# A change to a kernel

A Trainium2 kernel in Tile. Each change is traced through the code before it is run; then its result is given, and at the end why.

## The inputs

From the reference program:

~~~python
D_MODEL = 1024
BATCH = 1
SEQ = 1024
DEPTH = 1
GRID_W = 64
Q_BLOCK = 128
ROPE_THETA = 10000.0
EPS = 1e-6
H_A = 8
QK_NOPE = 64
QK_ROPE = 32
V_DIM_A = 64
Q_LORA = 256
KV_LORA = 128
H_B = 8
KV_B = 2
HD_B = 64
D_FF = 4 * D_MODEL
PLE_DIM = 256
IN_SPLITS = [Q_LORA, KV_LORA + QK_ROPE, H_B * HD_B, KV_B * HD_B, KV_B * HD_B, D_MODEL, D_MODEL]
D_IN = sum(IN_SPLITS)
kernel_name = "hybrid_mla_axial_gqa_gated_block"
_drawn_inputs = setup_inputs
def setup_inputs(seed: int = 0) -> dict:
    key = jax.random.key(seed)
    ks = jax.random.split(key, 24)
    f32 = jnp.float32
    def w(k, shape, fan_in):
        return jax.random.normal(k, shape, f32) * (fan_in ** -0.5)
    def gain(k, shape):
        return 1.0 + 0.05 * jax.random.normal(k, shape, f32)
    L = DEPTH
    return {
        "x": jax.random.normal(ks[0], (BATCH, SEQ, D_MODEL), f32),
        "p": jax.random.normal(ks[1], (DEPTH, BATCH, SEQ, PLE_DIM), f32),
        "g_mix": gain(ks[2], (L, D_MODEL)),
        "w_in": w(ks[3], (L, D_MODEL, D_IN), D_MODEL),
        "g_qa": gain(ks[4], (L, Q_LORA)),
        "w_qb": w(ks[5], (L, Q_LORA, H_A * (QK_NOPE + QK_ROPE)), Q_LORA),
        "g_kva": gain(ks[6], (L, KV_LORA)),
        "w_kvb": w(ks[7], (L, KV_LORA, H_A * (QK_NOPE + V_DIM_A)), KV_LORA),
        "g_qn": gain(ks[8], (L, HD_B)),
        "g_kn": gain(ks[9], (L, HD_B)),
        "w_oa": w(ks[10], (L, H_A * V_DIM_A, D_MODEL), H_A * V_DIM_A),
        "w_ob": w(ks[11], (L, H_B * HD_B, D_MODEL), H_B * HD_B),
        "w_o": w(ks[12], (L, D_MODEL, D_MODEL), D_MODEL),
        "g_mlp": gain(ks[13], (L, D_MODEL)),
        "w_up": w(ks[14], (L, D_MODEL, D_FF), D_MODEL),
        "w_down": w(ks[15], (L, D_FF, D_MODEL), D_FF),
        "g_ple": gain(ks[16], (L, D_MODEL)),
        "w_ple_gate": w(ks[17], (L, D_MODEL, D_MODEL), D_MODEL),
        "w_ple": w(ks[18], (L, PLE_DIM, D_MODEL), PLE_DIM),
        "g_final": gain(ks[19], (D_MODEL,)),
    }
def setup_inputs(seed=0):
    import zlib
    import numpy as np
    out = dict(_drawn_inputs(seed))
    spreads = {}
    factors = {'g_mix': 8.0,
     'g_qa': 8.0,
     'g_kva': 8.0,
     'g_qn': 8.0,
     'g_kn': 8.0,
     'g_ple': 200.0,
     'g_mlp': 5.852,
     'p': 3.418,
     'w_ple_gate': 4.874,
     'w_ple': 3.408}
    for name, (base, spread) in spreads.items():
        noise = np.random.default_rng([zlib.crc32(name.encode()), seed]).standard_normal(out[name].shape)
        drawn = base * np.exp(spread * noise) if base else spread * noise
        out[name] = __import__('jax').numpy.asarray(drawn.astype(out[name].dtype))
    for name, factor in factors.items():
        out[name] = (out[name] * factor).astype(out[name].dtype)
    return out
~~~

## The kernel

This version passes the check below. Parts that the changes do not touch are left out, as marked.

~~~python
from contextlib import ExitStack
import numpy as np
import concourse.bass as bass
from concourse import mybir
from concourse.masks import make_identity
from concourse._compat import with_exitstack
F32 = mybir.dt.float32
F32R = mybir.dt.float32r
BF16 = mybir.dt.bfloat16
F16 = mybir.dt.float16
U32 = mybir.dt.uint32
AF = mybir.ActivationFunctionType
ALU = mybir.AluOpType
AX = mybir.AxisListType
PSUM = bass.MemoryType.PSUM
P = 128
S = 1024
D = 1024
NS = S // P
# ... lines 20 to 26 stand in the diff
NPT = 3
REV = 1
STF = 1
# ... lines 30 to 43 stand in the diff
LE = [1, 1, 0, 1]
# ... lines 45 to 51 stand in the diff
HA, NOPE, ROPE, DVA = 8, 64, 32, 64
QKA = NOPE + ROPE
QL, KVL = 256, 128
HB, KVB, HDB = 8, 2, 64
DFF = 4096
PLE = 256
C_KV = QL
C_QB = QL + KVL + ROPE
C_KB = C_QB + HB * HDB
C_GATE = C_KB + 2 * KVB * HDB
SCALE_A = -float(QKA) ** -0.5
SCALE_B = -float(HDB) ** -0.5
@with_exitstack
def hybrid_block_kernel(ctx: ExitStack, tc, x, p, g_mix, w_in, g_qa, w_qb, g_kva, w_kvb, g_qn, g_kn,
                        w_oa, w_ob, w_o, g_mlp, w_up, w_down, g_ple, w_ple_gate, w_ple, g_final,
# ... lines 67 to 70 left out
    w_in, w_qb, w_kvb, w_oa, w_ob, w_o = w_in[0], w_qb[0], w_kvb[0], w_oa[0], w_ob[0], w_o[0]
    w_up, w_down, w_ple_gate, w_ple = w_up[0], w_down[0], w_ple_gate[0], w_ple[0]
    cpool = ctx.enter_context(tc.tile_pool(name="cpool", bufs=1))
    wpool = ctx.enter_context(tc.tile_pool(name="wpool", bufs=2))
    bpool = ctx.enter_context(tc.tile_pool(name="bpool", bufs=8))
    tp = ctx.enter_context(tc.tile_pool(name="tp", bufs=2))
    pstack = ctx.enter_context(ExitStack())
    def psum_pools(name, na, nb):
        pstack.close()
        return [pstack.enter_context(tc.tile_pool(name=f"ps{x}{name}", bufs=n, space=PSUM, reuse_waits="tile"))
                for x, n in (("A", na), ("B", nb))]
    psA, psB = psum_pools("z", 2, 4)
    def sub(o, a, b):
        dve.tensor_tensor(o, a, b.bitcast(F32), ALU.subtract)
    def big(name, shape, dt=F32R):
        return bpool.tile(shape, dt, tag="big", name=name)
    def bank(name):
        return psB.tile([P, 512], F32, tag="b1", name=name)
    def bank2(name):
        t = psA.tile([P, 2, 512], F32, tag="b2", name=name)
        return t.rearrange("p a b -> p (a b)")
    def raw_tile(name, shape):
        return wpool.tile(shape, F32, tag="raw", name=f"raw_{name}")
    def load_split(name, src, shape, pool_=None, tag="w", eng=dve):
        q = wpool if pool_ is None else pool_
        raw = raw_tile(name, shape)
        for dst, s in src(raw):
            nc.sync.dma_start(dst, s)
        hi = q.tile(shape, F32R, tag=tag + "H", name=f"hi_{name}")
        act.copy(hi, raw)
        lo = q.tile(shape, F32R, tag=tag + "L", name=f"lo_{name}")
        eng.tensor_tensor(lo, raw, hi.bitcast(F32), ALU.subtract)
        return hi, lo
    def w_tile(name, w, r0, nr, c0, ncol, **kw):
        def src(raw):
            return [(raw, w[r0:r0 + nr * P, c0:c0 + ncol].rearrange("(k p) c -> p k c", p=P))]
        return load_split(name, src, [P, nr, ncol], **kw)
    def mm3(ps, pairs):
        n = len(pairs)
        for i, (ah, al, bh, bl) in enumerate(pairs):
            pe.matmul(ps, ah, bh, start=(i == 0), stop=False)
            pe.matmul(ps, ah, bl, start=False, stop=False)
            pe.matmul(ps, al, bh, start=False, stop=(i == n - 1))
    ident = cpool.tile([P, P], F32, name="ident")
    make_identity(nc, ident)
    mhalf = cpool.tile([P, 8], F32, name="mhalf")
# ... lines 117 to 123 stand in the diff
    kpe_rows = cpool.tile([P, NS, ROPE], F32, name="kpe_rows")
    sums = cpool.tile([P, HA + HB, NS], F32, name="sums")
    gmax = cpool.tile([P, 2], F32, name="gmax")
    back = cpool.tile([P, 6], F32, name="back")
    gates_d = tc.dram_tile([16, P, S], F32, name="gates_d")
    rs_d = tc.dram_tile([8, 2, 2, 512], F32, name="rs_d")
    o_d = tc.dram_tile([4, 2, P, 512], F32, name="o_d")
    vstack = ctx.enter_context(ExitStack())
    vp = vstack.enter_context(tc.tile_pool(name="vp", bufs=1, reuse_waits="tile"))
    Vb = vp.tile([P, NS, KVB, HDB * 2], F16, name="Vb")
    zstack = ctx.enter_context(ExitStack())
    zp = zstack.enter_context(tc.tile_pool(name="zp", bufs=2, reuse_waits="tile"))
    gqa_b = zp.tile([P, QL], F32, name="gqa_b", bufs=1)
    gkva_b = zp.tile([P, KVL], F32, name="gkva_b", bufs=1)
    gqn_b = zp.tile([P, HDB], F32, name="gqn_b", bufs=1)
    gkn_b = zp.tile([P, HDB], F32, name="gkn_b", bufs=1)
    cosb = zp.tile([P, NS, HDB], F32, name="cosb", bufs=1)
    sinb = zp.tile([P, NS, HDB], F32, name="sinb", bufs=1)
    def gain(q, name, src):
        t = q.tile([P, D], F32, tag="gain", name=name, bufs=1)
# ... lines 144 to 153 left out
        act.activation(scratch, src, AF.Square, accum_out=ssq)
# ... lines 155 to 162 left out
    def norm_cols(name, xn, dh, dl, c0, pair=True):
# ... lines 164 to 172 left out
    def rope_b(name, rows, g, s, nh):
        w = nh * HDB
        r3 = rows.rearrange("p (h c) -> p h c", h=nh)
        sq = zp.tile([P, 512], F32, tag="ra", name=f"sq_{name}", bufs=1)
        act.activation(sq[:, :w], rows, AF.Square)
        ssq = tp.tile([P, 8], F32, tag="hss", name=f"hs_{name}")
        dve.reduce_sum(ssq[:, :nh], sq[:, :w].rearrange("p (h c) -> p h c", h=nh), axis=AX.X)
        r = rstd(name, ssq[:, :nh], nh, HDB)
        dve.tensor_tensor(r3, r3, r[:, :nh].unsqueeze(2).broadcast_to([P, nh, HDB]), ALU.mult)
        dve.tensor_tensor(r3, r3, g.unsqueeze(1).broadcast_to([P, nh, HDB]), ALU.mult)
        t1 = zp.tile([P, 512], F32, tag="rc", name=f"t1_{name}", bufs=1)
        dve.tensor_tensor(t1[:, :w].rearrange("p (h c) -> p h c", h=nh), r3,
                          cosb[:, s].unsqueeze(1).broadcast_to([P, nh, HDB]), ALU.mult)
        t2 = zp.tile([P, 512], F32, tag="rb", name=f"t2_{name}", bufs=1)
        q5 = rows.rearrange("p (h a t c) -> p h a t c", h=nh, a=2, t=2)
        t5 = t2[:, :w].rearrange("p (h a t c) -> p h a t c", h=nh, a=2, t=2)
        sb = sinb[:, s].rearrange("p (a t c) -> p a t c", a=2, t=2)
        for a in range(2):
            dve.tensor_tensor(t5[:, :, a], q5[:, :, a, ::-1, :],
                              sb[:, a].unsqueeze(1).broadcast_to([P, nh, 2, 16]), ALU.mult)
        pool.tensor_tensor(rows, t1[:, :w], t2[:, :w], ALU.add)
    def rope_a(name, dst, src, s, nh):
        t1 = tp.tile([P, 4, 32], F32, tag="rd", name=f"a1_{name}", bufs=1)
        t2 = tp.tile([P, 4, 32], F32, tag="re", name=f"a2_{name}", bufs=1)
        s4 = src.rearrange("p h (t c) -> p h t c", t=2)
        cb = cosa[:, s].unsqueeze(1).broadcast_to([P, nh, 2, 16])
        sb = sina[:, s].unsqueeze(1).broadcast_to([P, nh, 2, 16])
        dve.tensor_tensor(t1[:, :nh].rearrange("p h (t c) -> p h t c", t=2), s4, cb, ALU.mult)
# ... lines 201 to 222 stand in the diff
    hH = [big(f"hH{h}", [P, NK, 512]) for h in range(2)]
    hL = [big(f"hL{h}", [P, NK, 512]) for h in range(2)]
    za = big("za", [P, NS, NA], F32)
    def row_mm(name, s, ws, ncol):
        ps = bank(f"z_{name}_{s}")
        h, sl = s // 4, slice((s % 4) * P, (s % 4 + 1) * P)
        mm3(ps[:, :ncol], [(hH[h][:, k, sl], hL[h][:, k, sl]) + ws(k) for k in range(NK)])
        return ps
    def quad(name, w, c0, **kw):
        t = [w_tile(f"{name}_{j}", w, 4 * P * j, 4, c0, 256, **kw) for j in range(2)]
        return lambda k: (t[k // 4][0][:, k % 4], t[k // 4][1][:, k % 4])
    def chunk_a(s):
        act.copy(za[:, s], row_mm("a", s, lambda k: (aH[:, k], aL[:, k]), NA)[:, :NA])
    gmix_b = None
    for s in range(NS):
        xt = zp.tile([P, D], F32, tag="xs", name=f"x{s}", bufs=3)
        nc.sync.dma_start(xt, x[s * P:(s + 1) * P, :])
        if s == 0:
            gmix_b = gain(zp, "gmix_b", g_mix)
        junk = zp.tile([P, D], BF16, tag="junk", name=f"junk{s}", bufs=1)
        norm_rows(f"mix{s}", xt, xt, junk, gmix_b)
        norm_cols(f"mix{s}", xt, hH[s // 4], hL[s // 4], (s % 4) * P, pair=s > 0)
        for u in range(2 * s, 2 * s + 2) if s < 2 else ():
            ks = slice(2 * u, 2 * u + 2)
            raw = zp.tile([P, 2, NA], F32, tag=("zH", "zL")[u % 2], name=f"raw_a{u}")
            nc.sync.dma_start(raw, w_in[2 * u * P:(2 * u + 2) * P, 0:NA].rearrange("(k p) c -> p k c", p=P))
            act.copy(aH[:, ks], raw)
            (dve if u < 2 else pool).tensor_tensor(aL[:, ks], raw, aH[:, ks].bitcast(F32), ALU.subtract)
        if s > 0:
            chunk_a(s - 1)
    for t, src in ((gqa_b, g_qa), (gkva_b, g_kva), (gqn_b, g_qn), (gkn_b, g_kn)):
        nc.sync.dma_start(t, src.broadcast_to(list(t.shape)))
    for t, src in ((cosa, cos_a), (sina, sin_a), (cosb, cos_b), (sinb, sin_b)):
        nc.sync.dma_start(t, src)
    dve.tensor_scalar(gqn_b, gqn_b, SCALE_B, None, op0=ALU.mult)
# ... lines 258 to 280 stand in the diff
    ckvH, ckvL = ckv[:, 0], ckv[:, 1]
    kb_rows = zp.tile([P, NS, KVB * HDB], F32, tag="gain", name="kb_rows", bufs=1)
    kv_k = ckv[:, 2].rearrange("p (a b) -> p a b", a=4)
    cq = big("cq", [P, 4, S])
    qb_rows = big("qb_rows", [P, NS, HB * HDB], F32)
    def lat_rows(s):
        rope_a(f"kpe{s}", kpe_rows[:, s:s + 1], za[:, s, C_KV + KVL:NA].unsqueeze(1), s, 1)
        for nm, c0, w, g in (("cq", 0, QL, gqa_b), ("ck", C_KV, KVL, gkva_b)):
            v = za[:, s, c0:c0 + w]
            junk = zp.tile([P, D], BF16, tag="junk", name=f"junk{nm}{s}", bufs=1)
            r = row_rstd(f"{nm}{s}", v, junk[:, :w], w)
            dve.scalar_tensor_tensor(v, v, r[:, 0:1], g, op0=ALU.mult, op1=ALU.mult)
    def lat_cols(s):
        pt = bank(f"ct{s}")
        for k in range(3):
            pe.transpose(pt[:, k * P:(k + 1) * P], za[:, s, k * P:(k + 1) * P], ident)
        v = pt[:, :256].rearrange("p (k s) -> p k s", k=2)
        sl = slice(s * P, (s + 1) * P)
        act.copy(cq[:, 0:2, sl], v)
# ... lines 300 to 321 stand in the diff
        for i in range(4):
            pe.transpose(pt[:, i * P:(i + 1) * P], kb_rows[:, 4 * h + i], ident)
        sl = slice(512 * h, 512 * (h + 1))
        for v in range(KVB):
            a, b = slice(64 * v, 64 * v + 64), slice(64 - 64 * v, 128 - 64 * v)
            act.copy(Kb[a, 2 * v, sl], pt[a])
            act.copy(Kb[b, 2 * v, sl], pt[a])
            sub(Kb[a, 2 * v + 1, sl], pt[a], Kb[a, 2 * v, sl])
            sub(Kb[b, 2 * v + 1, sl], pt[a], Kb[a, 2 * v, sl])
    qa_rows, Va, kvw = [None, None], [None, None], [None, None]
    qbw = [None, None]
    def prep_qa(g, s, **kw):
        if s == 0:
            qa_rows[g] = big(f"qa_rows{g}", [P, NS, 4, QKA], F32)
            qbw[g] = w_tile(f"qb_{g}", w_qb, 0, 2, 384 * g, 384, **kw)
        wh, wl = qbw[g]
        ps = bank(f"qa{g}_{s}")
        sl = slice(s * P, (s + 1) * P)
        mm3(ps[:, :384], [(cq[:, k, sl], cq[:, 2 + k, sl], wh[:, k], wl[:, k]) for k in range(2)])
        yield
# ... lines 342 to 366 stand in the diff
        sl = slice(s * P, (s + 1) * P)
        mm3(v, [(ckvH[:, sl], ckvL[:, sl], vh, vl)])
        yield
        act.copy(Va[g][:, s, :, 0:64], v)
        dve.tensor_tensor(Va[g][:, s, :, 64:128], v, Va[g][:, s, :, 0:64], ALU.subtract)
    def gate(d, h, q, tag, bufs):
        wh, wl = w_tile(f"g{d}_{h}", w_in, 0, NK, C_GATE + d * P, P)
        ps = bank(f"gt{d}_{h}")
        mm3(ps, [(wh[:, k], wl[:, k], hH[h][:, k], hL[h][:, k]) for k in range(NK)])
# ... lines 376 to 389 stand in the diff
            next(t, None)
    zstack.close()
    psA, psB = psum_pools("a", SA, 8 - 2 * SA - AVB)
    psV = pstack.enter_context(tc.tile_pool(name="psV", bufs=AVB, space=PSUM, reuse_waits="tile")) if AVB else psB
    QT = KT = None
    with tc.tile_pool(name="ap", bufs=2, reuse_waits="tile") as ap:
        def prep_qb(j, h):
            pt = bank(f"qbt{j}_{h}")
            for i in range(4):
                pe.transpose(pt[:, i * P:(i + 1) * P], qb_rows[:, 4 * h + i, 128 * j:128 * (j + 1)], ident)
            yield
            sl = slice(512 * h, 512 * (h + 1))
            for v in range(2):
                a, b = slice(64 * v, 64 * v + 64), slice(64 - 64 * v, 128 - 64 * v)
                slot = 2 * (j % 2) + v
                act.copy(QT[a, slot, sl], pt[a])
                sub(QT[b, slot, sl], pt[a], QT[a, slot, sl])
        def prep_kpe(h):
            nonlocal KT
            if h == 0:
                KT = big("KT", [P, 4, S])
            pt = bank(f"kpt{h}")
            for i in range(4):
                pe.transpose(pt[:ROPE, i * P:(i + 1) * P], kpe_rows[:, 4 * h + i], ident)
            yield
            sl = slice(512 * h, 512 * (h + 1))
            kp = ap.tile([ROPE, 512], F32R, tag="ot", name=f"kp{h}", bufs=OT)
            act.copy(kp, pt[:ROPE])
            for j in range(2):
                act.copy(KT[NOPE:QKA, 2 * j, sl], pt[:ROPE])
                sub(KT[NOPE:QKA, 2 * j + 1, sl], pt[:ROPE], kp)
        def prep_qT(hd, h):
            w = 2 * (hd % 2)
            sl = slice(512 * h, 512 * (h + 1))
            pt = bank(f"qat{hd}_{h}")
            for i in range(4):
                pe.transpose(pt[:QKA, i * P:(i + 1) * P], qa_rows[hd // 4][:, 4 * h + i, hd % 4], ident)
            yield
            act.mul(QT[:QKA, w, sl], pt[:QKA], SCALE_A)
# ... lines 429 to 442 stand in the diff
                if hd < HB:
                    q = QT[:, 2 * ((hd // 2) % 2) + hd % 2, sl]
                    kv = hd // (HB // KVB)
                    pe.matmul(ps[:, ks], q, Kb[:, 2 * kv, ks], start=True, stop=False)
                    pe.matmul(ps[:, ks], q, Kb[:, 2 * kv + 1, ks], start=False, stop=True)
                else:
                    w = 2 * (hd % 2)
                    mm3(ps[:, ks], [(QT[:QKA, w, sl], QT[:QKA, w + 1, sl], KT[:QKA, w, ks], KT[:QKA, w + 1, ks])])
        def values(hd, kt):
            if hd < HB:
                return Vb[:, kt, hd // (HB // KVB)]
            return Va[(hd - HB) // 4][:, kt, (hd - HB) % 4]
        def softmax_tile(g, i):
            hd, qt = g // 2, 4 * (g % 2) + i
            ps = bank2(f"s{hd}_{qt}")
            scores(hd, ps, slice(qt * P, (qt + 1) * P))
            mx = ap.tile([P, 1], F32, tag="mx", name=f"mx{hd}_{qt}", bufs=4)
            e = ap.tile([P, S], F32, tag="P", name=f"p{hd}_{qt}", bufs=EB)
# ... lines 461 to 470 left out
            yield
            hl = ap.tile([P, 2, S], F16, tag="hl", name=f"hl{hd}_{qt}", bufs=HB_)
            if SPLIT:
                act.copy(hl[:, 0, :HX], e[:, :HX])
                dve.tensor_copy(hl[:, 0, HX:], e[:, HX:])
                pool.tensor_tensor(hl[:, 1, :LX], e[:, :LX], hl[:, 0, :LX], ALU.subtract)
                dve.tensor_tensor(hl[:, 1, LX:], e[:, LX:], hl[:, 0, LX:], ALU.subtract)
            else:
                if HE[(4 * g + i) % len(HE)]:
                    act.copy(hl[:, 0], e)
                else:
                    dve.tensor_copy(hl[:, 0], e)
                (pool if LE[(4 * g + i) % len(LE)] else dve).tensor_tensor(hl[:, 1], e, hl[:, 0], ALU.subtract)
            yield
            unit = 2 * g + i // 2
            while unit >= used[0] + NPT:
                yield
            filled.append(4 * g + i)
# ... lines 489 to 496 stand in the diff
            pe.transpose(pt[:8, :P], rs, ident)
            rt = ap.tile([8, P], F32, tag="rt", name=f"rt{e}_{h}", bufs=1)
            act.copy(rt, pt[:8, :P])
            nc.sync.dma_start(rs_d[e, h].rearrange("a (b c) -> (a b) c", c=P), rt)
        osp = [None, None]
        o_pair = {}
        def split_o(e, h):
            n, i = e // 4, e % 4
            if osp[n] is None:
                osp[n] = (big(f"oH{n}", [P, 4, S]), big(f"oL{n}", [P, 4, S]))
            sl = slice(512 * h, 512 * (h + 1))
            if e < 4:
                o = ap.tile([P, 512], F32, tag="oa", bufs=OA, name=f"oa{e}_{h}")
                nc.sync.dma_start(o, o_d[e, h])
            else:
                o = o_pair[e][:, sl]
            bc = ap.tile([P, 512], F32, tag="oa", name=f"bc{e}_{h}", bufs=OA)
            nc.sync.dma_start(bc, rs_d[e, h].unsqueeze(1).broadcast_to([2, 64, 512]))
            (dve if e == 7 else pool).tensor_tensor(o, o, bc, ALU.mult)
            yield
            oh, ol = osp[n]
            u = back[:, e // 2:e // 2 + 1] if e < 4 else back[:, e - 2:e - 1]
            act.mul(oh[:, i, sl], o, u)
            dve.scalar_tensor_tensor(ol[:, i, sl], o, u, oh[:, i, sl].bitcast(F32), op0=ALU.mult, op1=ALU.subtract)
        def finish_group(g, half, av):
            hd, h = g // 2, g % 2
            e = hd // 2
            yield
            t = ap.tile([P, 256], F32, tag="ot", name=f"ot_{g}_{half}", bufs=OT)
            if e not in o_pair:
                o_pair[e] = wpool.tile([P, S], F32, tag=("wH", "wL")[e % 2], name=f"o{e}")
            row = 64 * (hd % 2)
            a, b = slice(row, row + 64), slice(64 - row, 128 - row)
            c0 = 512 * h + 256 * half
            act.copy(t[a], av[b, :256])
            dve.tensor_tensor(o_pair[e][a, c0:c0 + 256], av[a, :256], t[a], ALU.add)
# ... lines 533 to 554 stand in the diff
            next(task)
            later.append(task)
        def settle():
            new = []
            for t in later[::-1] if REV else later:
                if next(t, True) is not True:
                    new.append(t)
            later[:] = new[::-1] if REV else new
        def step(n):
            if n < 4 * NG:
# ... lines 565 to 584 stand in the diff
            hd = g // 2
            av = None
            nf = len(fill[g])
            for t in range(2 * NS):
                half, kt = t // NS, t % NS
                if kt == 0:
                    av = psV.tile([P, 256], F32, tag="av", name=f"av{g}_{half}") if AVB else bank(f"av{g}_{half}")
                old, later[:] = list(later), []
                if not STF:
                    later[:] = old
                    settle()
# ... lines 596 to 607 stand in the diff
                    pe.matmul(av[:, :256], values(hd, kt), PT[(2 * g + half) % NPT][:, n, kt],
                              start=(kt + n == 0), stop=(kt + n == NS))
                if kt == NS - 1:
                    used[0] += 1
# ... lines 612 to 656 stand in the diff
        gmlp_b = gain(op, "gmlp_b", g_mlp)
        for h in range(2):
            for n in range(4):
                cs = slice(256 * n, 256 * (n + 1))
                ws = quad(f"wo{h}_{n}", w_o, 256 * n, **({"pool_": op, "tag": "z"} if n % 2 else {}))
                for s in range(4):
                    xr = op.tile([P, 256], F32, tag="xr", name=f"xr{h}_{n}_{s}", bufs=4)
                    r0 = (4 * h + s) * P
                    nc.sync.dma_start(xr, x[r0:r0 + P, cs])
                    ps = bank(f"wo{h}_{n}_{s}")
                    sl = slice(s * P, (s + 1) * P)
                    mm3(ps[:, :256], [(mH[h][:, k, sl], mL[h][:, k, sl]) + ws(k) for k in range(NK)])
                    dve.tensor_tensor(X[h][:, s, cs], ps[:, :256], xr, ALU.add)
            h2H.append(big(f"h2H{h}", [P, NK, 512]))
            h2L.append(big(f"h2L{h}", [P, NK, 512]))
            for s in range(4):
                xn = op.tile([P, D], F32, tag="xn", name=f"xn2_{h}_{s}")
                norm_rows(f"mlp{h}_{s}", X[h][:, s], xn, xn, gmlp_b)
                norm_cols(f"mlp{h}_{s}", xn, h2H[h], h2L[h], s * P)
    qp = ctx.enter_context(tc.tile_pool(name="qp", bufs=1, reuse_waits="tile"))
    epw = ctx.enter_context(tc.tile_pool(name="epw", bufs=2, reuse_waits="tile"))
# ... lines 678 to 680 left out
    with tc.tile_pool(name="fp", bufs=2, reuse_waits="tile") as fp:
        for b in range(NB):
            u2 = big(f"u2_{b}", [P, 2, 2, S])
            wu = [w_tile(f"up{2 * b + j}", w_up, 0, NK, (2 * b + j) * P, P) for j in range(2)]
            for h, j in ((0, 0), (0, 1), (1, 0), (1, 1)) if b == 0 else ((0, 0), (1, 0), (0, 1), (1, 1)):
                f = 2 * b + j
                wh, wl = wu[j]
# ... lines 688 to 731 left out
    ep = ctx.enter_context(tc.tile_pool(name="ep", bufs=2, reuse_waits="tile"))
    fss = epw.tile([P, NS, 4], F32, name="fss", bufs=1)
    gfin_b = gain(ep, "gfin_b", g_final.unsqueeze(0))
    for h in range(2):
        for n in range(4):
# ... lines 737 to 739 left out
            for s in range(4):
                sl = slice(s * P, (s + 1) * P)
                st = slice((4 * h + s) * P, (4 * h + s + 1) * P)
                pp = bank(f"pp{h}_{n}_{s}")
# ... lines 744 to 782 left out
def kernel(**inputs):
# ... lines 784 to 790 left out
    for name, a in src.items():
        arrays[f"in_{name}_dram"] = a
        args.append(nc.dram_tensor(f"in_{name}_dram", a.shape, mybir.dt.from_np(a.dtype), kind="ExternalInput").ap())
    for i, (shape, dtype) in enumerate(_OUTS):
        dt = mybir.dt.from_np(np.dtype(dtype))
        args.append(nc.dram_tensor(f"out_{i}_dram", shape, dt, kind="ExternalOutput").ap())
# ... lines 797 to 800 left out
~~~

## The check

Each version is built for the chip and then run in the instruction-level simulator with its race detector on. The run must end, and the outputs must be finite and agree with the reference within bounds. A version can fail by a data race, a semaphore race, a deadlock, NaN or inf, wrong values, a read of memory that it has not written, or a refusal by the build. The simulator fills memory that was never written with NaN and refuses most reads of bytes that still belong to an earlier tile. Tile gives a tile its slot at its first write; tiles of one tag take their slots in the order in which the code first writes them, while other ready work may be reordered; a deadlock over slots is found when the kernel is built. The race detector takes semaphore waits and drains, with what follows from them, as order. Queue order serves between TensorE's matmuls and transposes, except in the row-tile case below; on another engine it does not order a compute instruction's write after an earlier compute instruction's read, whatever the distance. It also counts as data races, when nothing orders them, two engines on one PSUM bank and 32-partition quadrant, reads included; two matmuls from different row tiles of one tiling mode into one bank and quadrant; and two Pool instructions in which different Q7 cores both read or both write the same 16 partitions, the cores being counted from each operand's start partition. A wait on an engine's compute instruction covers its earlier compute instructions. Most reads of SBUF or PSUM bytes last written under another tensor's name are refused, padding included.

## Change 1, to the kernel above

~~~diff
--- before.py
+++ after.py
@@ -20,7 +20,7 @@
 NK = D // P
 GRID_W = 64
 THETA = 10000.0
-SPR = 0
+SPR = 48
 LATE = 2
 EB = 3
 HB_ = 4
@@ -30,14 +30,14 @@
 SA = 2
 AVB = 0
 OA = 2
-SPL = [19, 20, 21, 22, 23, 24, 25, 26, 27, 27, 28, 28, 29, 30]
+SPL = [19, 20, 21, 22, 23, 24, 25, 26, 27, 27, 28, 28, 29, 30, 31]
 MA = 1
-Q0 = 4
+Q0 = 0
 SPLIT = 1
 HX = 384
 LX = 896
 GL = 2
-G0 = 1
+G0 = 6
 QB = 4
 TD = [3]
 HE = [1, 0, 1, 0]
@@ -45,7 +45,16 @@
 OT = 2
 MP = 2
 MY = 1
-SOFF = 3
+TL = {(28, 0): [0], (29, 0): [1], (29, 8): [0], (30, 0): [0], (30, 8): [1], (31, 0): [1], (31, 8): [2], (32, 0): [2, 2]}
+MA = 2
+KA = 4
+QS = [0,1,2,3,4,5,6,7]
+T8 = 8
+GP = {0: [13], 2: [14], 4: [15]}
+VS = [8, 11, 12]
+KD = 2
+KW = 2
+SOFF = 5
 SP = [0, 4]
 EPS = 1e-6
 PEAK = 15 * float(np.log(2))
@@ -117,7 +126,7 @@
     pool.memset(mhalf, -0.5)
     peak = cpool.tile([P, 1], F32, name="peak")
     pool.memset(peak, PEAK)
-    phalf = cpool.tile([P, 1], F32, name="phalf")
+    phalf = cpool.tile([P, 4], F32, name="phalf")
     pool.memset(phalf, 0.5)
     cosa = cpool.tile([P, NS, 2, 16], F32, name="cosa")
     sina = cpool.tile([P, NS, 2, 16], F32, name="sina")
@@ -201,22 +210,26 @@
         dve.tensor_tensor(t2[:, :nh].rearrange("p h (t c) -> p h t c", t=2), s4[:, :, ::-1, :], sb, ALU.mult)
         pool.tensor_tensor(dst, t1[:, :nh], t2[:, :nh], ALU.add)
     def value_scale(name, cols, unit, n, dst):
-        m = len(cols)
+        m, nk = len(cols), len(cols[0])
         ps = bank2(f"vs_{name}")
-        for k, c in enumerate(cols):
+        for k, c in enumerate(sum(cols, [])):
             pe.transpose(ps[:, k * P:(k + 1) * P], c, ident)
-        q = tp.tile([P, 4], F32, tag="vq", name=f"vq_{name}")
-        act.activation(ps[:, :m * P], ps[:, :m * P], AF.Square, accum_out=q[:, 0:1])
-        dve.tensor_tensor(q[:, 0:1], q[:, 0:1], gmax[:, unit:unit + 1], ALU.mult)
-        dve.tensor_scalar(q[:, 0:1], q[:, 0:1], float(n), 1e-30, op0=ALU.mult, op1=ALU.max)
-        pool.tensor_tensor(q[:, 1:2], q[:, 0:1], phalf, ALU.pow)
-        dve.tensor_scalar(q[:, 2:3].bitcast(U32), q[:, 1:2].bitcast(U32), 0x7f800000, None, op0=ALU.bitwise_and)
-        dve.tensor_scalar(dst, q[:, 2:3], 2.0 ** -14, None, op0=ALU.mult)
-        dve.tensor_scalar(q[:, 3:4], q[:, 2:3], 2.0 ** -14, None, op0=ALU.mult)
-        dve.reciprocal(q[:, 0:1], q[:, 3:4])
-        row = bank(f"vr_{name}")[:, :P]
-        pe.transpose(row, q[:, 0:1].broadcast_to([P, P]), ident)
-        return row
+        q = tp.tile([P, 4, 4], F32, tag="vq", name=f"vq_{name}", bufs=1)
+        a, b, c, d = (q[:, i, :m] for i in range(4))
+        for g in range(m):
+            v = ps[:, g * nk * P:(g + 1) * nk * P]
+            act.activation(v, v, AF.Square, accum_out=a[:, g:g + 1])
+        dve.tensor_scalar(a, a, gmax[:, unit:unit + 1], float(n), op0=ALU.mult, op1=ALU.mult)
+        dve.tensor_scalar(a, a, 1e-30, None, op0=ALU.max)
+        pool.tensor_tensor(b, a, phalf[:, :m], ALU.pow)
+        dve.tensor_scalar(c.bitcast(U32), b.bitcast(U32), 0x7f800000, None, op0=ALU.bitwise_and)
+        dve.tensor_scalar(dst, c, 2.0 ** -14, None, op0=ALU.mult)
+        dve.reciprocal(d, dst)
+        yield
+        rows = bank(f"vr_{name}")
+        for g in range(m):
+            pe.transpose(rows[:, g * P:(g + 1) * P], d[:, g:g + 1].broadcast_to([P, P]), ident)
+        yield rows[:, :m * P]
     NA = QL + KVL + ROPE
     aH = big("aH", [P, NK, NA])
     aL = big("aL", [P, NK, NA])
@@ -258,23 +271,12 @@
     for i, g in enumerate((gmix_b, gkva_b)):
         dve.tensor_reduce(gmax[:, i:i + 1], g, axis=AX.X, op=ALU.max, apply_absolute_value=True)
     dve.tensor_tensor(gmax, gmax, gmax, ALU.mult)
+    wq = quad("qb0", w_in, C_QB, pool_=zp, tag="z", eng=pool)
     raws = [raw_tile(f"k_{j}", [P, 4, 256]) for j in range(2)]
     for j in range(2):
         nc.sync.dma_start(raws[j], w_in[4 * P * j:4 * P * (j + 1), C_KB:C_KB + 256].rearrange("(k p) c -> p k c", p=P))
     chunk_a(NS - 1)
-    vrow = value_scale("b", [raws[k // 4][:, k % 4, P:2 * P] for k in range(NK)], 0, D, back[:, 0:1])
-    act.copy(back[64:128, 1:2], back[64:128, 0:1])
-    act.copy(back[0:64, 1:2], back[64:128, 0:1])
-    act.copy(back[64:128, 0:1], back[0:64, 0:1])
     wkt = []
-    for j in range(2):
-        v = raws[j][:, :, P:2 * P]
-        dve.tensor_tensor(v, v, vrow.unsqueeze(1).broadcast_to([P, 4, P]), ALU.mult)
-        hi = wpool.tile([P, 4, 256], F32R, tag="wH", name=f"hi_k{j}")
-        act.copy(hi, raws[j])
-        lo = wpool.tile([P, 4, 256], F32R, tag="wL", name=f"lo_k{j}")
-        pool.tensor_tensor(lo, raws[j], hi.bitcast(F32), ALU.subtract)
-        wkt.append((hi, lo))
     def wk(k):
         return wkt[k // 4][0][:, k % 4], wkt[k // 4][1][:, k % 4]
     ckv = big("ckv", [P, 3, S])
@@ -300,22 +302,42 @@
         act.copy(ckvH[:, sl], pt[:, 256:384])
         sub(cq[:, 2:4, sl], v, cq[:, 0:2, sl])
         sub(ckvL[:, sl], pt[:, 256:384], ckvH[:, sl])
+    def k_weights():
+        scale = value_scale("b", [[raws[k // 4][:, k % 4, P:2 * P] for k in range(NK)]], 0, D, back[:, 0:1])
+        next(scale)
+        act.copy(back[64:128, 1:2], back[64:128, 0:1])
+        act.copy(back[0:64, 1:2], back[64:128, 0:1])
+        act.copy(back[64:128, 0:1], back[0:64, 0:1])
+        yield
+        vrow = next(scale)
+        for j in range(2):
+            v = raws[j][:, :, P:2 * P]
+            dve.tensor_tensor(v, v, vrow.unsqueeze(1).broadcast_to([P, 4, P]), ALU.mult)
+            hi = wpool.tile([P, 4, 256], F32R, tag="wH", name=f"hi_k{j}")
+            act.copy(hi, raws[j])
+            lo = wpool.tile([P, 4, 256], F32R, tag="wL", name=f"lo_k{j}")
+            pool.tensor_tensor(lo, raws[j], hi.bitcast(F32), ALU.subtract)
+            wkt.append((hi, lo))
+        yield
+    def q_rows(j, s):
+        act.copy(qb_rows[:, s, 256 * j:256 * (j + 1)], row_mm(f"qb{j}", s, wq, 256)[:, :256])
+    kw = k_weights()
+    for s in range(NS):
+        q_rows(0, s)
+        lat_rows(s)
+        if s in (KW, KW + KD):
+            next(kw)
+    wq = quad("qb1", w_in, C_QB + 256, pool_=zp, tag="z", eng=pool)
     for s in range(NS):
         ps = row_mm("k", s, wk, 256)
         act.copy(kb_rows[:, s], ps[:, 0:128])
         v = ps[:, 128:256].rearrange("p (v c) -> p v c", v=KVB)
         act.copy(Vb[:, s, :, 0:64], v)
         dve.tensor_tensor(Vb[:, s, :, 64:128], v, Vb[:, s, :, 0:64], ALU.subtract)
-        lat_rows(s)
-    for j in range(2):
-        kw = {"pool_": zp, "tag": "z", "eng": pool} if j == 0 else {"eng": pool}
-        wq = quad(f"qb{j}", w_in, C_QB + 256 * j, **kw)
-        for s in range(NS):
-            act.copy(qb_rows[:, s, 256 * j:256 * (j + 1)], row_mm(f"qb{j}", s, wq, 256)[:, :256])
-            if j == 0:
-                lat_cols(s)
-            else:
-                rope_b(f"kb{s}", kb_rows[:, s], gkn_b, s, KVB)
+        lat_cols(s)
+    for s in range(NS):
+        q_rows(1, s)
+        rope_b(f"kb{s}", kb_rows[:, s], gkn_b, s, KVB)
     Kb = big("Kb", [P, 4, S])
     def prep_kb(h):
         pt = bank(f"kbt{h}")
@@ -342,25 +364,29 @@
         v = ps[:, :384].rearrange("p (h c) -> p h c", h=4)
         act.copy(qa_rows[g][:, s, :, 0:NOPE], v[:, :, 0:NOPE])
         rope_a(f"qa{g}_{s}", qa_rows[g][:, s, :, NOPE:QKA], v[:, :, NOPE:QKA], s, 4)
-    def prep_va(g, s):
-        if s == 0:
-            if g == 0:
-                both = big("Va", [P, 2, NS, 4, 128], F16)
-                Va[:] = [both[:, i] for i in range(2)]
-            raw = raw_tile(f"kvb_{g}", [P, 2, 4, 64])
-            kv4 = w_kvb[:, 512 * g:512 * (g + 1)].rearrange("p (h t c) -> p t h c", h=4, t=2)
-            for t in range(2):
-                nc.sync.dma_start(raw[:, t], kv4[:, t])
-            for i in range(2):
-                v = raw[:, 1, 2 * i:2 * i + 2]
-                row = value_scale(f"a{g}{i}", [v.rearrange("p h c -> p (h c)")], 1, KVL, back[:, 2 + 2 * g + i:3 + 2 * g + i])
-                dve.tensor_tensor(v, v, row.rearrange("p (h c) -> p h c", h=2), ALU.mult)
+    def kvb_weights():
+        raw = zp.tile([P, 2, HA, 64], F32, tag="gain", name="raw_kvb", bufs=1)
+        kv4 = w_kvb.rearrange("p (h t c) -> p t h c", h=HA, t=2)
+        for t in range(2):
+            nc.sync.dma_start(raw[:, t], kv4[:, t])
+        yield
+        flat = raw[:, 1].rearrange("p h c -> p (h c)")
+        scale = value_scale("a", [[flat[:, P * i:P * (i + 1)]] for i in range(4)], 1, KVL, back[:, 2:6])
+        next(scale)
+        yield
+        dve.tensor_tensor(flat, flat, next(scale), ALU.mult)
+        for g in range(2):
             hi, lo = (zp.tile([P, 4, 64], F32R, tag=t, name=f"{t}_kvb{g}") for t in ("zH", "zL"))
             kh, kl = (kv_k[:, 2 * g + i].rearrange("p (h c) -> p h c", h=4) for i in range(2))
             for a, b, t in ((hi, lo, 1), (kh, kl, 0)):
-                act.copy(a, raw[:, t])
-                sub(b, raw[:, t], a)
+                v = raw[:, t, 4 * g:4 * (g + 1)]
+                act.copy(a, v)
+                sub(b, v, a)
             kvw[g] = [kh, kl, hi, lo]
+        both = big("Va", [P, 2, NS, 4, 128], F16)
+        Va[:] = [both[:, i] for i in range(2)]
+        yield
+    def prep_va(g, s):
         vh, vl = kvw[g][2:]
         ps = bank(f"va{g}_{s}")
         v = ps[:, :256].rearrange("p (h c) -> p h c", h=4)
@@ -376,14 +402,17 @@
         t = q.tile([P, 512], F32, tag=tag, name=f"gst{d}_{h}", bufs=bufs)
         act.activation(t, ps, AF.Sigmoid)
         nc.sync.dma_start(gates_d[d, :, 512 * h:512 * (h + 1)], t)
+    kv = kvb_weights()
     for d in range(16):
         gate(d, 0, zp, "xs", 3)
         if d < NS:
             rope_b(f"qb{d}", qb_rows[:, d], gqn_b, d, HB)
         if d in (3, 4):
             prep_kb(d - 3)
+        if d in VS:
+            next(kv)
     under = [prep_va(g, t) for g in range(2) for t in range(NS)]
-    for d in range(16 - GL):
+    for d in range(16 - sum(map(len, GP.values()))):
         gate(d, 1, zp, "xs", 3)
         for t in [under.pop(0) for _ in range(min(len(under), 2))] if d >= G0 else ():
             next(t)
@@ -429,14 +458,19 @@
             dve.scalar_tensor_tensor(QT[:QKA, w + 1, sl], pt[:QKA], SCALE_A, QT[:QKA, w, sl].bitcast(F32),
                                      op0=ALU.mult, op1=ALU.subtract)
         def prep_kT(hd, h):
-            w, j = 2 * (hd % 2), hd % 4
-            kh, kl = kvw[hd // 4][:2]
+            j = hd % 4
+            kh, kl = (t[:, j:j + 2].rearrange("p h c -> p (h c)") for t in kvw[hd // 4][:2])
             sl = slice(512 * h, 512 * (h + 1))
             pk = bank(f"kat{hd}_{h}")
-            mm3(pk[:NOPE], [(kh[:, j], kl[:, j], ckvH[:, sl], ckvL[:, sl])])
+            mm3(pk, [(kh, kl, ckvH[:, sl], ckvL[:, sl])])
             yield
-            act.copy(KT[:NOPE, w, sl], pk[:NOPE])
-            sub(KT[:NOPE, w + 1, sl], pk[:NOPE], KT[:NOPE, w, sl])
+            for i in range(2):
+                while done < 8 * (HB + hd + i - 1):
+                    yield
+                assert done <= 8 * (HB + hd + i)
+                v, w = pk[64 * i:64 * i + 64], 2 * i
+                act.copy(KT[:NOPE, w, sl], v)
+                sub(KT[:NOPE, w + 1, sl], v, KT[:NOPE, w, sl])
         def scores(hd, ps, sl):
             for n in range(2):
                 ks = slice(512 * n, 512 * (n + 1))
@@ -489,8 +523,11 @@
             dst = PT[unit % NPT].rearrange("p n k q -> p (n k) q")
             nc.sync.dma_start(dst[:, :, (i % 2) * P:(i % 2 + 1) * P],
                               hl.rearrange("p n k -> p (n k)"), transpose=True)
+            if hd % 2 == 1 and i == 3:
+                yield
+                sum_rows(hd // 2, g % 2)
         used, filled = [0], []
-        def finish_pair(e, h):
+        def sum_rows(e, h):
             rs = ap.tile([P, 8], F32, tag="rs", name=f"rs{e}_{h}", bufs=1)
             dve.reciprocal(rs.rearrange("p (a b) -> p a b", a=2), sums[:, 2 * e:2 * e + 2, 4 * h:4 * h + 4])
             pt = bank(f"rst{e}_{h}")
@@ -533,22 +570,41 @@
             if hd % 2 == 1 and half == 1:
                 if e < 4:
                     nc.sync.dma_start(o_d[e, h], o_pair[e][:, 512 * h:512 * (h + 1)])
-                finish_pair(e, h)
+        us, ow = {}, {}
+        def mix(d, n):
+            if d % 2 == 0:
+                ow[n] = w_tile(f"ow{d}_{n}", (w_ob, w_oa)[n], 0, 4, d * P, 2 * P)
+            wh, wl = (t[:, :, (d % 2) * P:(d % 2 + 1) * P] for t in ow[n])
+            gg = ap.tile([P, S], F32, tag="hl", name=f"gg{d}_{n}", bufs=HB_)
+            nc.sync.dma_start(gg, gates_d[8 * (1 - n) + d])
+            if n == 0:
+                us[d] = ap.tile([P, 2, 512], F32, tag="P", name=f"u{d}_0", bufs=EB)
+                yield
+                pp = bank2(f"y{d}_0")
+            oh, ol = osp[n]
+            for h in range(2):
+                sl = slice(512 * h, 512 * (h + 1))
+                y = pp[:, sl] if n == 0 else bank(f"y{d}_1_{h}")
+                mm3(y, [(wh[:, e], wl[:, e], oh[:, e, sl], ol[:, e, sl]) for e in range(4)])
+                u = us[d][:, h] if n == 0 else ap.tile([P, 512], F32, tag="oa", name=f"u{d}_1_{h}", bufs=OA)
+                dve.tensor_tensor(u, y, gg[:, sl], ALU.mult)
+                yield u
+        mixes = [mix(d, 0) for d in range(NK)]
+        tail = dict(TL)
         NG = 2 * (HA + HB)
         fill = {g: [] for g in range(NG)}
         for j in range(1, HB // 2):
             fill[max(0, 4 * j - QB)] += [prep_qb(j, h) for h in range(2)]
         fill[11] += [prep_kpe(h) for h in range(2)]
         for hd in range(HA):
-            fill[12 + 2 * hd] += [prep_kT(hd, 0), prep_kT(hd, 1)]
             fill[13 + 2 * hd] += [prep_qT(hd, 0), prep_qT(hd, 1)]
         todo = [prep_qa(1, s) for s in range(NS)]
         for n in range(Q0, NS):
-            fill[(n - Q0) // 3].append(prep_qa(0, n))
-        for g in range(8, NG):
+            fill[QS[n]].append(prep_qa(0, n))
+        for g in range(T8, NG):
             for n in range(min(len(todo), TD[min(g, len(TD) - 1)])):
                 fill[g].append(todo.pop(0))
-        for n in range(14):
+        for n in range(15):
             fill[SPL[n]].append(split_o(n // 2, n % 2))
         later = []
         def begin(task):
@@ -565,20 +621,17 @@
                 begin(softmax_tile(n // 4, n % 4))
         QT = big("QT", [P, 4, S])
         PT = big("PT0", [P, 2, 2, NS, 256], F16)
-        PT = [PT[:, i] for i in range(2)]
-        PT += [ap.tile([P, 2, NS, 256], F16, name=f"PT{i}", bufs=1) for i in range(2, NPT)]
+        PT = [ap.tile([P, 2, NS, 256], F16, name=f"PT{i}", bufs=1) for i in range(2, NPT)] + [PT[:, i] for i in range(2)]
         for h in range(2):
             begin(prep_qb(0, h))
         settle()
-        gate(14, 1, ap, "ot", OT)
-        step(0)
-        step(1)
-        settle()
-        gate(15, 1, ap, "ot", OT)
-        for n in range(2, 4 + SOFF):
-            settle()
+        for n in range(4 + SOFF):
+            for d in GP.get(n, ()):
+                gate(d, 1, ap, "ot", OT)
+            if n > 0:
+                settle()
             step(n)
-            if n - 2 < Q0:
+            if n - 2 in range(Q0):
                 begin(prep_qa(0, n - 2))
         done = 4 + SOFF
         for g in range(NG):
@@ -596,12 +649,18 @@
                 if kt in SP:
                     step(done)
                     done += 1
+                    hd2 = (done + KA) // 8 - HB
+                    if (done + KA) % 16 == 0 and hd2 in range(HA):
+                        for h in range(2):
+                            begin(prep_kT(hd2, h))
                 if STF:
                     new, later[:] = list(later), old
                     settle()
                     later.extend(new)
                 while len(fill[g]) > nf * (2 * NS - 1 - t) // (2 * NS):
                     begin(fill[g].pop(0))
+                for d in tail.get((g, t), ()):
+                    next(mixes[d])
                 if kt == 0:
                     assert all(2 * (2 * g + half) + i in filled for i in range(2))
                 for n in range(2):
@@ -612,45 +671,24 @@
                     begin(finish_group(g, half, av))
         while later:
             settle()
-        for h in range(2):
-            begin(split_o(7, h))
+        begin(split_o(7, 1))
+        for d in tail.get((NG, 0), ()):
+            next(mixes[d])
         settle()
-    vstack.close()
-    psA, psB = psum_pools("m", 2, 4)
-    mH = [None, None]
-    mL = [None, None]
-    with tc.tile_pool(name="mp", bufs=3, reuse_waits="tile") as mp:
-        for h in range(2):
-            mH[h] = big(f"mH{h}", [P, NK, 512])
-            mL[h] = big(f"mL{h}", [P, NK, 512])
-        us = {}
-        def mix(d, n):
-            wh, wl = w_tile(f"ow{d}_{n}", (w_ob, w_oa)[n], 0, 4, d * P, P, pool_=mp, tag="ow")
-            gg = mp.tile([P, S], F32, tag="gg", name=f"gg{d}_{n}", bufs=4)
-            nc.sync.dma_start(gg, gates_d[8 * (1 - n) + d])
-            if n == 0:
-                pp = bank2(f"y{d}_{n}")
-                ys = [pp[:, 0:512], pp[:, 512:1024]]
-            else:
-                ys = [bank(f"y{d}_{n}_{h}") for h in range(2)]
-            oh, ol = osp[n]
-            for h in range(2):
-                sl = slice(512 * h, 512 * (h + 1))
-                mm3(ys[h], [(wh[:, e], wl[:, e], oh[:, e, sl], ol[:, e, sl]) for e in range(4)])
-                u = mp.tile([P, 512], F32, tag=f"u{n}", name=f"u{d}_{n}_{h}", bufs=2 * MA + 2 if n == 0 else 2)
-                dve.tensor_tensor(u, ys[h], gg[:, sl], ALU.mult)
-                us[d, n, h] = u
+        mH = [big(f"mH{h}", [P, NK, 512]) for h in range(2)]
+        mL = [big(f"mL{h}", [P, NK, 512]) for h in range(2)]
         for i in range(NK + MA):
             if i < NK:
-                mix(i, 0)
+                for _ in mixes[i]:
+                    pass
             d = i - MA
             if d >= 0:
-                mix(d, 1)
-                for h in range(2):
-                    u = us[d, 0, h]
-                    pool.tensor_tensor(u, u, us[d, 1, h], ALU.add)
+                u0 = us[d]
+                for h, u in enumerate(mix(d, 1)):
+                    pool.tensor_tensor(u, u, u0[:, h], ALU.add)
                     act.copy(mH[h][:, d], u)
                     sub(mL[h][:, d], u, mH[h][:, d])
+    vstack.close()
     X = [big(f"X{h}", [P, 4, D], F32) for h in range(2)]
     h2H, h2L = [], []
     with tc.tile_pool(name="op", bufs=2, reuse_waits="tile") as op:
~~~

### Trace

1. The hunks in order.
 - Constants: `SPR = 48`, 15 entries in `SPL`, `Q0 = 0`, `G0 = 6` (was 1), new `TL`, `GP`, `VS`, `KD`, `KW`, `KA`, `QS`, `T8`, `SOFF = 5`.
 - `phalf` grows to [P, 4].
 - `value_scale` becomes a generator over groups; `q` is [P, 4, 4], one buffer, with one bank2 and one bank.
 - The K/V weight scaling moves into `k_weights`; `qb0` is loaded earlier; the row loops are reordered (tags `raw`, `wH`, `wL`, `zH`, `zL`, `big`).
 - `prep_va` loses its set-up to `kvb_weights`, which uses tag `gain` and holds the `Va` tile() call.
 - The second gate loop is shortened by the gates in `GP`.
 - `prep_kT` computes two heads per matmul and waits on `done`.
 - `sum_rows` moves into the softmax task; `mix` moves into the attention pool (tags `hl`, `P`, `oa`, `wH`, `wL`).
 - PT slices are reordered; the start loop and the tail are rewritten; the `mp` pool goes.

2. `value_scale` for "b": m = 1, nk = 8, so 8 transposes fill 1024 columns of a bank2. One Square covers them with `accum_out=a[:, 0:1]`. Then `a` is multiplied by `gmax` and n, floored, raised to 0.5 and masked; `dst` is written, and `dve.reciprocal(d, dst)` reads it under the name just written. The pow on Pool touches SBUF only. For "a": m = 4, nk = 1, 512 columns, four accumulators, `dst = back[:, 2:6]`. `split_o` reads `back[:, e - 2:e - 1]` for e = 4 to 7, hence columns 2 to 5. Indices agree.

3. Is `wkt` filled before `wk` reads it? `if s in (KW, KW + KD)` gives s = 2 and s = 4. The first `next(kw)` runs to the first yield in `k_weights`; the second fills both pairs and yields. The `row_mm("k", s, wk, 256)` loop comes after. That closes it.

4. Tag `gain`, one buffer: gmix_b is last read by the gmax reduction, kb_rows is last read in `prep_kb` at d = 3 and 4, and `raw_kvb` is first written at d = 8. `VS = [8, 11, 12]` gives three `next(kv)` calls, matching its three yields: the load, the scale, then the splits and `Va[:] = ...`. So `kvw` and `Va` exist before `under` is consumed.

5. Tag `big`, 8 slots: aH, aL, hH0, hL0, hH1, hL1 and za take seven and qb_rows the eighth. cq and ckv then need aH and aL, whose last reader is `chunk_a(7)`, already emitted. Kb needs za, finished by `lat_cols`. Va is first written in `prep_va(0, 0)`, after the 16 half-0 gates, so it takes a slot left by hH0 or hL0. No cycle appears there, and Va's slot carries bytes of an earlier tile.

6. Who writes all of Va now? `under = [prep_va(g, t) for g in range(2) for t in range(NS)]` holds 2 x 8 = 16 generators, ending with (1, 6) and (1, 7). The loop is `for d in range(16 - sum(map(len, GP.values())))`; `GP` holds [13], [14], [15], so d runs 0 to 12. Tasks are popped under `if d >= G0` with G0 = 6, two per trip: d = 6 pops (0,0) and (0,1); d = 7 pops (0,2) and (0,3); d = 9 pops (0,6) and (0,7); d = 10 pops (1,0) and (1,1); d = 12 pops (1,4) and (1,5). Seven trips, 14 tasks.

7. Is the count resolved elsewhere? The old loop popped tasks at d = 1 to 13, 13 trips with room for 26 tasks, so it emptied the list. In the new one `next(t)` and the unchanged `next(t, None)` both sit inside the inner loop and finish only the popped tasks; then `zstack.close()` follows. `under` is not mentioned again in any printed line: `fill`, `todo`, the start loop over `GP` and the tail never take from it. Generators (1, 6) and (1, 7) are therefore never advanced, not even to their matmuls.

8. Consequence: `act.copy(Va[g][:, s, :, 0:64], v)` and the subtract into columns 64:128 never run for g = 1, s = 6 and 7. `values(hd, kt)` returns `Va[(hd - HB) // 4][:, kt, (hd - HB) % 4]`. For hd = 12, g = 24, the loop over `t in range(2 * NS)` reaches kt = 6 in the first half and issues a `pe.matmul` on `Va[1][:, 6, 0]`. Nothing under the name Va has written those bytes; the slot last held another big tile (step 5). The read is refused, on any schedule.

9. Could something stop it before? For `prep_kT`, (done + 4) % 16 == 0 in the group loop gives done = 60, 76, 92 and 108, so hd2 = 0, 2, 4, 6. For hd = 0 the waits are done >= 56 and done >= 64, with `assert done <= 64`. Steps come every four t, settle runs every t, so the resumption at 64 happens before 65. The asserts hold. `j:j + 2` at j = 0 or 2 gives 128 stationary columns and a full-partition bank.

10. `sum_rows` runs once for each odd head and half, at i == 3, before the matching `split_o` reads `rs_d`; `split_o(7, 0)` lands in `fill[31]`, with (7, 1) at the end. The 15 `SPL` entries match `range(15)`.

11. `mix`, tags `wH` and `wL`, two buffers: ow0_0 is written at g = 28, then o7 needs o5's slot in `wL`. o5's last readers are the two `split_o(5, h)` tasks in `fill[28]`, which do not depend on o7. ow2_0 in `wH` needs o6, read last by `split_o(6, 1)` at g = 30. No cycle shows. The total of SBUF cannot be formed from the printed lines.

12. Weighing: the build meets no refusal or slot cycle in the lines checked. The certain fault is the two unadvanced `prep_va` tasks, leaving a quarter of `Va[1]` unwritten when head 12 reads it. Forecast: the simulator refuses that read, of memory never written under that tile or still holding another tile's data.

Verdict before the run: it reads memory that it has not written, or goes out of bounds (chance of passing: 3 in 100).

### Result

The version read memory that it had not written, or went out of bounds.

~~~text
RuntimeError: Attempt to read data for sbuf tensor Va_2222 (id: 333) accessed memory that's potentially conflicting with
  - hL0_112 (line 95, id: 27)
~~~

## Trying a fix

Steps 6 to 8 found this fault: `Va_2222` is the `Va` tile, and `hL0_112` is the earlier big tile whose bytes remain where `prep_va(1, 6)` and `prep_va(1, 7)` never wrote. A repair must supply the eighth two-task trip before `zstack.close()`; `G0` sets that count directly.

~~~diff
--- before.py
+++ after.py
@@ -38,5 +38,5 @@
 LX = 896
 GL = 2
-G0 = 6
+G0 = 5
 QB = 4
 TD = [3]
~~~

With `G0 = 5` the trips d = 5 to 12 number eight and take all 16 tasks, so both groups of `Va` are written for every s. The half-0 gates and `kvb_weights` still come first, so the new first trip finds its weights and slot. No SBUF tile is added. What remains is a race or a wrong value behind the refused read, chiefly in the moved `mix` and paired `prep_kT`; their order and indices recount well. Chance of passing: 77 in 100.

The patched version passed the check.

The run confirms that with `G0 = 5` the read is no longer refused and the outputs agree with the reference; the patched version was not run on a chip. This cures the fault: every task in `under` is now advanced to its writes. The eighth two-task trip is not the only repair, as the text before the run has it: by the code, three tasks per trip, or a drain of `under` between the loop and `zstack.close()`, would also reach all 16 (not run). It gives up one trip of the later start that the change gave the `prep_va` tasks. The count has no slack: another entry in `GP` would strand two tasks again.

## Why change 1 failed

The deciding rule is the check's own: most reads of bytes that still belong to an earlier tile are refused, and this matmul's read is one of them. A tile() call and a slot do not make bytes readable; each `prep_va` task must be advanced to its writes.

Before the change the lines were protected by slack: `G0 = 1` and `range(16 - GL)` gave 13 trips, room for 26 tasks against 16.

A chip would be harmed too, by the code: the matmul would take leftover bytes as float16 values for heads 12 to 15 (not run).

The trace in hindsight. Steps 6 to 8 decided it. Step 5 had already named `hL0` as a possible earlier owner of the slot, and the message confirms it.

Step 9 is inexact: it gives "`assert done <= 64`" for both waits of hd = 0. That bound holds for i = 0; for i = 1, `8 * (HB + hd + i)` is 72. Its conclusion stands.

The patched version changes `G0` alone, and its pass agrees with what steps 4, 9 and 11 conclude on the reuse of `gain`, the `prep_kT` asserts and the `mix` tags. The trace named no second fault, and the run showed none.

To carry over. When a change shortens a loop or delays its start, and that loop also drains a work list, multiply the remaining trips by the items taken per trip and compare with the list's length; what is left over must be drained elsewhere before the bytes it fills are read.
